# A change to a kernel

A Trainium2 kernel in raw Bass. Each change is traced through the code before it is run; then its result is given, and at the end why.

## The inputs

From the reference program:

~~~python
D_MODEL = 1024
BATCH = 1
SEQ = 256
DEPTH = 2
DEC_BATCH = 8
DEC_SEQ = 1
PAST_LEN = 1024
PAGE_SIZE = 128
N_EVEN = (DEPTH + 1) // 2
N_ODD = DEPTH // 2
H_A = 8
HD_A = 64
GDN_CONV = 4
GDN_CHUNK = 64
H_B = 8
DK_B = 64
DV_B = 64
HGRN_CHUNK = 32
H_C = 8
HD_C = 64
MOBA_BLOCK = 256
MOBA_TOPK = 3
MOBA_QBLOCK = 64
N_BUCKETS = 32
MAX_DISTANCE = 128
S5_GROUPS = 32
S5_GROUP_CH = 16
S5_STATE = 64
N_MEM = 256
MEM_H = 4
MEM_HD = 128
D_FF = 2816
FFN_CONV = 3
EPS = 1e-6
EV_IN = 4 * H_A * HD_A + 2 * H_A + H_B * (2 * DK_B + 2 * DV_B)
OD_IN = 3 * H_C * HD_C + S5_GROUPS * S5_GROUP_CH
EV_OUT = H_A * HD_A + H_B * DV_B
OD_OUT = H_C * HD_C + S5_GROUPS * S5_GROUP_CH
kernel_name = 'hybrid_gdn_hgrn2_moba_s5_decoder_step'
~~~

The reference program's inputs, by name, type and shape:

~~~text
x_prompt: float32 [1, 256, 1024]
x_sample: float32 [8, 1, 1024]
state_gdn_conv: float32 [1, 8, 3, 1536]
state_gdn: float32 [1, 8, 8, 64, 64]
state_hgrn: float32 [1, 8, 8, 64, 64]
cache_moba_k: float32 [1, 80, 128, 8, 64]
cache_moba_v: float32 [1, 80, 128, 8, 64]
state_s5_re: float32 [1, 8, 32, 64]
state_s5_im: float32 [1, 8, 32, 64]
cache_mem_k: float32 [2, 8, 256, 4, 128]
cache_mem_v: float32 [2, 8, 256, 4, 128]
state_ffn_conv: float32 [2, 8, 2, 2816]
page_table: int32 [8, 8]
mem_prompt: float32 [1, 256, 1024]
rel_bias: float32 [32, 8]
hgrn_lb_raw: float32 [3, 512]
norm_mix: float32 [2, 1024]
norm_mem: float32 [2, 1024]
norm_memkv: float32 [2, 1024]
norm_ffn: float32 [2, 1024]
mem_wq: float32 [2, 1024, 512]
mem_wkv: float32 [2, 1024, 1024]
mem_gq: float32 [2, 128]
mem_gk: float32 [2, 128]
mem_wo: float32 [2, 512, 1024]
ffn_w_gu: float32 [2, 1024, 5632]
ffn_conv_w: float32 [2, 3, 2816]
ffn_conv_b: float32 [2, 2816]
ffn_w_down: float32 [2, 2816, 1024]
ev_w_in: float32 [1, 1024, 4112]
ev_w_out: float32 [1, 1024, 1024]
gdn_conv_w: float32 [1, 4, 1536]
gdn_A_log: float32 [1, 8]
gdn_dt_bias: float32 [1, 8]
gdn_norm: float32 [1, 64]
hgrn_norm: float32 [1, 64]
od_w_in: float32 [1, 1024, 2048]
od_w_out: float32 [1, 1024, 1024]
moba_gq: float32 [1, 64]
moba_gk: float32 [1, 64]
s5_A_re: float32 [1, 32, 64]
s5_A_im: float32 [1, 32, 64]
s5_log_dt: float32 [1, 32]
s5_B_re: float32 [1, 32, 64, 16]
s5_B_im: float32 [1, 32, 64, 16]
s5_C_re: float32 [1, 32, 16, 64]
s5_C_im: float32 [1, 32, 16, 64]
s5_D: float32 [1, 32, 16]
s5_glu_w: float32 [1, 512, 1024]
~~~

## The kernel

This version passes the check below. Parts that the changes do not touch are left out, as marked.

~~~python
import math
from contextlib import ExitStack
import numpy as np
import concourse.bass as bass
from concourse import mybir
F32 = mybir.dt.float32
I32 = mybir.dt.int32
R32 = mybir.dt.float32r
ALU = mybir.AluOpType
ACT = mybir.ActivationFunctionType
AX = mybir.AxisListType.X
D = 1024
KC = D // 128
L = 256
NS = 8
T = L + NS
H = 8
HC = 4
HD = 64
# ... lines 20 to 50 left out
for _name, _w in [("ident", 128), ("ones", 128), ("bd", 128), ("neg", 128), ("i2", 64), ("lev", LEV * 64),
# ... lines 52 to 57 left out
def constants():
# ... lines 59 to 64 left out
    put("bd", (p[:, None] // 64 == p[None] // 64) * 1.0)
# ... lines 66 to 92 left out
def make_plan():
    order, slots, slot_of = [], [], {}
    used = [0]
    def lin(name, tiles, per_slot, cols, first=0, after=None):
        for m in range(first, tiles):
            if m % per_slot == 0:
                slots.append(("w", name, m // per_slot, cols, None))
            slot_of[(name, m)] = len(slots) - 1
            order.append(("lin", name, m))
            slots[-1] = slots[-1][:4] + (("lin", name, m),)
            if after:
                after(m)
    def stream(name, i, cols, last):
# ... lines 106 to 108 left out
        slots.append(("w" if name[0] == "c" else "page", name, i, cols, last))
        slot_of[(name, i)] = len(slots) - 1
    def memory(l):
        name = f"mem{l}"
        lin(f"memk{l}", 2, 2, 2048)
        order.append(("ss", "mem", l))
        lin(f"memk{l}", MH, 2, 2048, 2)
        lin(f"wq{l}", MH, 2, 2048, after=lambda m: order.append(("hn", f"memk{l}", m)))
        lin(f"memv{l}", 2, 2, 2048,
            after=lambda m: order.extend([("hn", f"memq{l}", 2 * m), ("hn", f"memq{l}", 2 * m + 1)]))
        lin(f"memv{l}", MH, 2, 2048, 2, after=lambda m: m == 2 and order.extend([("S", name, 0), ("S", name, 1)]))
        def samples(kind, short, g):
            for i in (2 * g, 2 * g + 1):
                stream(f"{kind}{l}", i, 2048, (short, name, g) if i % 2 else None)
            order.append((short, name, g))
        samples("ck", "sc", 0)
        order.extend([("PT", name, 0), ("S", name, 2), ("mvt", l, 0), ("mvt", l, 1), ("PT", name, 1)])
        samples("ck", "sc", 1)
        order.extend([("O", name, 0), ("S", name, 3), ("O", name, 1), ("PT", name, 2), ("pt", name, 0)])
        samples("cv", "so", 0)
        samples("cv", "so", 1)
        order.extend([("O", name, 2), ("PT", name, 3), ("sx", name), ("O", name, 3)])
        lin(f"wo{l}", KC, 4, 2048)
    def attend(name, n, between):
        for i in range(n + 2):
            if i < n:
                order.append(("S", name, i))
            between(i, 0)
            if 0 <= i - 1 < n:
                order.append(("PT", name, i - 1))
            between(i, 1)
            if 0 <= i - 2 < n:
                order.append(("O", name, i - 2))
    def ffn(l):
        lin(f"gu{l}", 2 * FT, 2, 2048, after=lambda m: m or order.append(("ss", "ffn", l)))
        lin(f"down{l}", KC, 1, SLOTW)
    order.append(("ab",))
    order.append(("ss", "mix", 0))
    lin("ev_in_a", 4, 2, 2048)
    lin("ev_in_a", 8, 2, 2048, 4, lambda m: order.append(("hn", "l2", m - 4)))
    order.append(("gc",))
    lin("ev_in_a", 12, 2, 2048, 8, lambda m: order.append(("hn", "l2", m - 4)))
    lin("ev_in_a", 16, 2, 2048, 12, lambda m: order.extend([(n, m - 12) for n in ("bcB", "bcG", "bcL", "gr")]))
    for t in range(NCH):
        order.extend([("trk", t), ("trv", t)])
    G4 = [(t, par) for t in range(NCH) for par in range(2)]
    for g in G4:
        order.append(("KK", g))
    for g in G4:
        order.append(("X1", g))
    for l in range(1, LEV):
        for g in G4:
            order.append(("T1", l, g))
        for g in G4:
            order.append(("Z", l, g))
    for n, t in (("TL", 0), ("WL", 1)):
        for g in G4:
            order.append((n, g))
        order.extend([("QK", (t, par)) for par in range(2)])
    lin("ev_in_b", 1, 2, 2048)
    order.append(("u", 0))
    lin("ev_in_b", 2, 2, 2048, 1)
    order.extend([("o", 0, 0), ("o", 0, 1), ("S", "gdn", 0)])
    lin("ev_in_b", 3, 2, 2048, 2)
    order.extend([("ks", 0), ("ks", 1)])
    lin("ev_in_b", 4, 2, 2048, 3)
    order.extend([("u", 1), ("o", 1, 0), ("o", 1, 1), ("S", "gdn", 1)])
    lin("ev_in_b", 8, 2, 2048, 4)
    for i in range(HC):
        order.append(("su", "gdn", i))
# ... lines 179 to 186 stand in the diff
        order.append(("att", g))
    for k in range(L // HCK):
        order.append(("kv", k))
    for t in range(NCH):
        order.extend([("half", 2 * t), ("half", 2 * t + 1), ("ho", (t, 0)), ("ho", (t, 1))])
    for c in (0, 2):
        order.extend([("half", 4 + c // 2), ("hn", "hgrn", c), ("hn", "hgrn", c + 1)])
    order.extend([("half", 6), ("half", 7)])
    lin("ev_out", 4, 2, 2048)
    order.append(("ss", "memkv", 0))
    lin("ev_out", KC, 2, 2048, 4)
    for i in range(HC):
        order.append(("su", "hgrn", i))
    memory(0)
    ffn(0)
    def key_pages(i):
        for n in (2 * i, 2 * i + 1):
            stream("pk", n, 2048, ("sc", "moba", n // 4) if n % 4 == 3 else None)
        if n % 4 == 3:
            order.append(("sc", "moba", n // 4))
    def inputs(m):
        if m == 0:
            order.append(("ss", "mix", 1))
        if m == 2:
            order.extend([("bx",), ("bs", 0), ("bs", 1)])
        if 2 <= m < 10:
            order.append(("hn", "moba", m - 2))
        if m >= 9 and m % 2:
            key_pages((m - 9) // 2)
    lin("od_in", 16, 2, 2048, after=inputs)
    order.extend([("vt", 0), ("vt", 1)])
    def pages(i, part):
        if part:
            return
        if i == 0:
            order.append(("self",))
        if i < 4:
            key_pages(4 + i)
        if i == 4:
            order.extend([("s5ab", 0), ("s5ab", 1), ("s5k",)])
        if i == 5:
            order.extend([("s5s", j) for j in range(4)])
        if i == 7:
            order.extend([("pt", "moba", j) for j in range(4)])
        if i == 8:
            order.extend([("s5x", 0), ("s5x", 1)])
    attend("moba", H, pages)
    for n in range(0, NT, 2):
        for m in (n, n + 1):
            stream("pv", m, 2048, ("so", "moba", m // 4) if m % 4 == 3 else None)
        if m % 4 == 3:
            order.append(("so", "moba", m // 4))
        if n + 2 < NT:
            order.extend([("s5x", n + 2), ("s5x", n + 3)])
        if n % 4 == 0 and n:
            order.append(("s5y", n // 4 - 1))
    order.extend([("s5y", 3), ("sx", "moba")])
    lin("glu", 8, 4, 2048)
    lin("od_out", 4, 2, 2048)
    order.append(("ss", "memkv", 1))
    lin("od_out", KC, 2, 2048, 4)
    memory(1)
    ffn(1)
    return order, slots, slot_of
def build(nc, A):
    order, slots, slot_of = make_plan()
# ... lines 253 to 256 left out
    for k in order:
        if k[0] == "hn":
# ... lines 259 to 262 left out
    for s, (kind, _, _, _, _) in enumerate(slots):
        seen[s % SLOTS] += 16 * (4 if kind == "page" else 1)
        slot_value.append(seen[s % SLOTS])
    with ExitStack() as ctx:
# ... lines 267 to 275 left out
        def bank(key):
            return banks[no[key] % NBANK]
# ... lines 278 to 323 left out
        ident, ones, bd = cst("ident"), cst("ones"), cst("bd")
# ... lines 325 to 333 left out
        psum_full = sem("psum_full")
# ... lines 335 to 337 left out
        (con_in, vec_in, x_in, pages_in, hist_in, memx_in, sgs_in, shs_in, fh_in, s5_in, bias_in) = [
            sem(n) for n in ("con_in", "vec_in", "x_in", "pages_in", "hist_in", "memx_in", "sgs_in", "shs_in",
# ... lines 340 to 352 left out
        fk_ready, lf_ready, dec_ready, exp_ready, hg_dve, hg_pool, att_zero, hq_ready = [
            sem(n) for n in ("fk_ready", "lf_ready", "dec_ready", "exp_ready", "hg_dve", "hg_pool", "att_zero", "hq_ready")]
# ... lines 355 to 367 left out
        def full(eng, key):
            eng.wait_ge(psum_full, no[key] + 1)
# ... lines 370 to 429 left out
        qfs, e = place(e, HC, NS)
        qks, e = place(e, HC, NS)
# ... lines 432 to 440 left out
        shs, _ = place(0, HC, NS, HD)
# ... lines 442 to 538 left out
                               for at in range(4 * i, 4 * i + 4)]
                if s >= SLOTS:
                    last = slots[s - SLOTS][4]
                    if last[0] == "used":
                        sp.wait_ge(pages_used, last[1])
                    else:
                        full(sp, last)
                dst = ring[:, s % SLOTS, 0:w]
                if kind == "w":
                    sp.dma_start(dst, A[name][i]).then_inc(ring_full[s % SLOTS], 16)
                    continue
                pool = A["pool_k"] if name == "pk" else A["pool_v"]
                for j, page in enumerate(numbers):
                    sp.dma_start(dst[:, 512 * j:512 * (j + 1)].unsqueeze(1),
                                 pool[bass.ds(page, 1)].rearrange("a p n -> p a n")).then_inc(ring_full[s % SLOTS], 16)
        @block.gpsimd
        def _(pool):
            step = Steps(pool, pool_step)
            stores = [0]
            def store(dst, src, done=None):
                pool.dma_start(dst, src).then_inc(done or stored, 16)
                if not done:
                    stores[0] += 1
            step(nc.gpsimd.memset(rmask, 1.0))
            nc.gpsimd.memset(rmask.rearrange("p (k c) -> p k c", c=HCK)[:, :, 0:1], 0.0).then_inc(pads_ready, 1)
            nc.gpsimd.memset(zqkv[:, :, 0:3], 0.0).then_inc(pads_ready, 1)
            pool.dma_start(ch[:, :, :], A["gconv"]).then_inc(hist_in, 16)
            pool.wait_ge(hist_in, 16)
            drained(pool, ("lin", "ev_in_a", 11))
            nc.gpsimd.tensor_copy(cvo[:, :, 0:3], zqkv[:, :, 256:259])
            nc.gpsimd.tensor_copy(cvo[:, :, 3:19], ch[:, :, 8:24])
            nc.gpsimd.tensor_copy(cvo[:, :, 19:27], zqkv[:, :, 259:267]).then_inc(cvo_ready, 1)
            pool.wait_ge(cvo_ready, 1)
            store(A["o_gconv"], cvo[:, :, :])
            pool.wait_ge(con2_in, 16)
            nc.gpsimd.tensor_copy(xt.rearrange("p g (n k) -> p (g n) k", n=4),
                                  cst("i2", 64).unsqueeze(1).broadcast_to([128, 16, 64])).then_inc(xt_clear, 1)
            full(pool, ("ss", "mix", 0))
            pool.wait_ge(xt_clear, 1)
            nc.gpsimd.memset(xw[64:128], 0.0).then_inc(xt_clear, 1)
            pool.wait_ge(xt_clear, 2)
            for gi, g in enumerate(G4):
                drained(pool, ("Z", LEV - 1, g))
                nc.gpsimd.tensor_copy(block_of(xw, gi, 1, 1), half_of(xt, gi, 1)).then_inc(xt_wide, 1)
            full(pool, ("TL", G4[3]))
            pool.dma_start(sgs, A["sgs"]).then_inc(sgs_in, 16)
            drained(pool, ("S", "gdn", NCH - 1))
            store(A["o_gdn"], sg[:, :, :])
            pool.wait_ge(sgs_in, 16)
            pool.wait_ge(w_ready, 1)
            nc.gpsimd.tensor_tensor(sgs, sgs, egc[:, :, 1:9].unsqueeze(3).broadcast_to([128, HC, NS, HD]),
                                    ALU.mult).then_inc(sdec_ready, 1)
            pool.wait_ge(sst_ready, 4)
            pool.dma_start(A["o_sgs"], sgs).then_inc(sgs_out, 16)
            pool.wait_ge(sgs_out, 16)
            full(pool, ("sO", "gdn"))
            pool.dma_start(shs, A["shs"]).then_inc(shs_in, 16)
            nc.gpsimd.memset(attb, 0.0).then_inc(att_zero, 1)
            for m in range(4):
                drained(pool, ("lin", "ev_in_b", m))
            pool.wait_ge(exp_ready, 4)
            pool.wait_ge(fk_ready, HC)
            nc.gpsimd.tensor_copy(fl, qin[:, :, HCK - 1::HCK]).then_inc(hg_pool, 1)
# ... lines 602 to 608 stand in the diff
            full(pool, ("ho", G4[3]))
            drained(pool, ("lin", "ev_in_b", 11))
            nc.gpsimd.tensor_tensor(hws2, cst("i2", 64).unsqueeze(1).unsqueeze(1).broadcast_to([128, HC, NS, HD]),
                                    zi[:, :, L:T].unsqueeze(3).broadcast_to([128, HC, NS, HD]),
                                    ALU.mult).then_inc(w_ready, 1)
            drained(pool, ("kv", 7))
            store(A["o_hgrn"], SH[0], hg_stored)
            def memory_io(l):
                if l == 0:
                    pool.wait_ge(sst_ready, 8)
                    store(A["o_shs"], shs, hg_stored)
                else:
                    full(pool, ("sx", "moba"))
                    pool.dma_start(h[:, :, 0:NM], A["memx"]).then_inc(memx_in, 16)
                pool.wait_ge(hn_done, hn_no[(f"memk{l}", MH - 1)] + 1)
                store(A["o_memk"][l], mk, mem_stored)
                drained(pool, ("lin", f"memv{l}", MH - 1))
                store(A["o_memv"][l], mv, mem_stored)
            def ffn_rows(l):
                full(pool, ("lin", f"wo{l}", KC - 1))
                nc.gpsimd.memset(gb[:, :, 0:2], 0.0).then_inc(fpads, 1)
                pool.dma_start(fh, A["fh"][l]).then_inc(fh_in, 16)
                pool.wait_ge(fh_in, 16 * (l + 1))
                for i in range(FT + 2):
                    if i < FT:
                        drained(pool, ("lin", f"gu{l}", 2 * i))
                        nc.gpsimd.tensor_copy(fo[:, i, 0:2], gb[:, i % 3, 2 + L - 2:2 + L])
                        nc.gpsimd.tensor_copy(fo[:, i, 10:18], gb[:, i % 3, 2 + L:2 + T]).then_inc(fcopy_done, 1)
                    if i >= 2:
                        pool.wait_ge(ah_ready, l * FT + i - 1)
                        nc.gpsimd.tensor_tensor(act_lo[:, i - 2, :], act_[:, i - 2, :],
                                                act_hi[:, i - 2, :].bitcast(F32), ALU.subtract).then_inc(al_ready, 1)
                nc.gpsimd.tensor_copy(fo[:, :, 2:10], fh[:, :, 8:16]).then_inc(fcopy_done, 1)
                pool.wait_ge(fcopy_done, (FT + 1) * (l + 1))
                store(A["o_ffn"][l], fo, ffn_stored)
            memory_io(0)
            ffn_rows(0)
            full(pool, ("ss", "mix", 1))
            pool.dma_start(s5b, A["s5b"]).then_inc(s5_in, 16)
            pool.dma_start(s5c, A["s5c"]).then_inc(s5_in, 16)
            pool.wait_ge(ffn_stored, 16)
            pool.dma_start(s5bt, A["s5bt"]).then_inc(s5_in, 16)
            drained(pool, ("bx",))
            pool.dma_start(A["bias_x"], bxs).then_inc(bx_stored, 16)
            full(pool, ("lin", "od_in", 15))
            pool.dma_start(s5h, A["s5h"]).then_inc(s5h_in, 16)
            pool.wait_ge(hn_done, hn_no[("moba", 7)] + 1)
            store(A["o_k"], zo[:, 4:8, :], kv_stored)
            drained(pool, ("lin", "od_in", 11))
            store(A["o_v"], zo[:, 8:12, :], kv_stored)
            for i in range(NT // 2):
                pool.wait_ge(s5_g, 4 * (i + 1))
                nc.gpsimd.tensor_copy(hl[:, :, 2 * i:2 * i + 2],
                                      gg[:, i % 2, :, :, LS - 1].rearrange("p n q -> p q n")).then_inc(s5_end, 1)
            pool.wait_ge(s5_hs, 3)
            store(A["o_s5"], s5o[:, :, :, :])
            memory_io(1)
            ffn_rows(1)
            drained(pool, ("lin", "down1", KC - 1))
            store(A["y"], x[:, :, :])
            for s_, n in ((stored, stores[0]), (hg_stored, 2), (mem_stored, 4), (ffn_stored, 2), (kv_stored, 2)):
                pool.wait_ge(s_, 16 * n)
        @block.scalar
        def _(act):
# ... lines 673 to 678 left out
            def f(out, in_, func, **k):
                if func in (ACT.Ln, ACT.Exp):
                    log_exp_tables()
                elif func not in (ACT.Copy, ACT.Square, ACT.Identity):
                    table[0] = ""
                return nc.scalar.activation(out, in_, func, **k)
            def norm(i):
# ... lines 686 to 690 left out
                if seen["hn"]:
                    act.wait_ge(hr_ready, seen["hn"])
# ... lines 693 to 697 left out
            seen = {"hn": 0, "norm": 0}
# ... lines 699 to 709 left out
            def hn_square(name, i, w, src):
                if i >= 2:
                    full(act, ("hn", name, i - 2))
                f(hsq[:, (hn_no[(name, 0)] + i) % 2, 0:w], src, ACT.Square).then_inc(hsq_ready, 1)
            def hn_roots(name, i, w, mean):
                first = hn_no[(name, 0)] + i
                log_exp_tables()
                full(act, ("hn", name, i + 1))
# ... lines 718 to 720 left out
                for m in range(2):
                    key = ("hn", name, i + m)
                    drain(f(lnb[:, m, 0:w], bank(key)[:, 0:w], ACT.Ln, scale=mean, bias=epsc), key)
                for m in range(2):
                    j = first + m
                    drained(act, ("hn", name, i + m))
# ... lines 727 to 729 left out
                seen["hn"] = first + 2
# ... lines 731 to 841 left out
            def so_copy(name):
                copy_out(("sO", name), oT[:, :, L:T], bank(("sO", name))[:, 0:32].rearrange("p (c s) -> p c s", c=HC))
            def in_b(m):
                key = ("lin", "ev_in_b", m)
# ... lines 846 to 849 left out
                elif m < 8:
                    f(zf[:, m - 4, :], b, ACT.Sigmoid)
                    drain(f(zk[:, m - 4, :], b, ACT.Sigmoid, scale=-1.0), key)
                elif m < 12:
# ... lines 854 to 874 left out
            so_copy("gdn")
# ... lines 876 to 882 left out
            def out_rows(name):
                def src(i):
                    drained(act, ("sO", name))
                    return oT[:, i, :]
                return src
            headnorm("gdn", HC, T, 1.0 / HD, out_rows("gdn"), lambda i: in_b(12 + i))
# ... lines 889 to 896 left out
            headnorm("hgrn", HC, T, 1.0 / HD, out_rows("hgrn"))
# ... lines 898 to 1057 left out
                f(ygl[:, c, :], tmpy[:, c, :], ACT.Gelu_apprx_tanh).then_inc(s5_gl2, 1)
            drained(act, ("sx", "moba"))
            for c in range(HC):
                key = ("lin", "glu", 2 * c + 1)
                full(act, key)
                if c >= 2:
                    drained(act, ("lin", "glu", 2 * (c - 2)))
                drain(f(tmp[:, c % 2, :], bank(key)[:, 0:T], ACT.Sigmoid), key)
            memory_norm(1)
            squares("od_out")
            memory(1)
            ffn(1)
        @block.tensor
        def _(pe):
            at = [0]
            def begin(key):
                assert order[at[0]] == key, (order[at[0]], key)
                if at[0] >= NBANK:
                    pe.wait_ge(psum_free[at[0] % NBANK], at[0] // NBANK)
                return bank(key)
            def end(ins):
                ins.then_inc(psum_full, 1)
                at[0] += 1
            def mm(out, lhsT, rhs, start=True, stop=True):
                return nc.tensor.matmul(out, lhsT, rhs, start=start, stop=stop, skip_group_check=True)
            def tr(out, in_):
                return nc.tensor.transpose(out, in_, ident)
            def norm(i):
                kind, l = norms[i]
                w = NM if kind == "memkv" else T
                b = begin(("ss", kind, l))
                total = {"memkv": mh[:, 0, :], "ffn": square_of(0)}.get(kind, sq[:, 0, 0:w])
                pe.wait_ge(sum_ready, i + 1)
                end(mm(b[:, 0:w], ones, total))
            def hready(i):
                n = hnorms.index(norms[i])
                return lambda k: pe.wait_ge(h_ready, KC * n + k + 1)
            def open_(key):
                assert at[0] <= no[key] < at[0] + NBANK
                if no[key] >= NBANK:
                    pe.wait_ge(psum_free[no[key] % NBANK], no[key] // NBANK)
                return bank(key)
            def close(ins, key):
                assert order[at[0]] == key
                end(ins)
            def slot(name, i):
                n = slot_of[(name, i)]
                pe.wait_ge(ring_full[n % SLOTS], slot_value[n])
                return ring[:, n % SLOTS, :]
            def slot_done(ins, name, i):
                last = slots[slot_of[(name, i)]][4]
                if last[0] == "used":
                    ins.then_inc(pages_used, 1)
                else:
                    close(ins, last)
            def lin(name, m, kc, per_slot, src, w, ready=None):
                b = begin(("lin", name, m))
                s = slot_of[(name, m)]
                if m % per_slot == 0:
                    pe.wait_ge(ring_full[s % SLOTS], slot_value[s])
                for k in range(kc):
                    if ready and m == 0:
                        ready(k)
# ... lines 1121 to 1126 stand in the diff
                pe.wait_ge(ring_full[s % SLOTS], slot_value[s])
                for k in range(KC):
                    beside(k)
                    o = ((m % 2) * KC + k) * 128
                    ins = mm(b[:, 0:T], ring[:, s % SLOTS, o:o + 128], src[:, k, 0:T], k == 0, k == KC - 1)
                close(ins, ("lin", name, m))
            def out_half(m, k):
                b = open_(("half", m)) if k == 0 else bank(("half", m))
                s = slot_of[("ev_out", m)]
                if k == 0:
                    pe.wait_ge(ring_full[s % SLOTS], slot_value[s])
                o = ((m % 2) * KC + k) * 128
                ins = mm(b[:, 0:T], ring[:, s % SLOTS, o:o + 128], mix[:, k, 0:T], k == 0, k == 3)
                if k == 3:
                    close(ins, ("half", m))
            def half_product(name, m, k0, src, ready=None):
                b = open_(("lin", name, m)) if k0 == 0 else bank(("lin", name, m))
                s = slot_of[(name, m)]
                pe.wait_ge(ring_full[s % SLOTS], slot_value[s])
                for k in range(k0, k0 + 4):
                    if ready and m == 0:
                        ready(k)
                    o = ((m % 2) * KC + k) * 128
                    ins = mm(b[:, 0:T], ring[:, s % SLOTS, o:o + 128], src[:, k, 0:T], k == 0, k == KC - 1)
                if k0:
                    close(ins, ("lin", name, m))
            def lin3(name, m, kc, per_slot, hi, lo, ready):
                b = begin(("lin", name, m))
                s = slot_of[(name, m)]
                n = split_no[s]
                if m % per_slot == 0:
                    pe.wait_ge(wl_ready, n + 1)
                for k in range(kc):
                    if m == 0:
                        ready(k)
                    o = ((m % per_slot) * kc + k) * 128
                    wh, wl = w_hi[:, n % 2, o:o + 128], ring_r[:, s % SLOTS, o:o + 128]
                    mm(b[:, 0:T], wh, hi[:, k, :], k == 0, False)
                    mm(b[:, 0:T], wh, lo[:, k, :], False, False)
                    ins = mm(b[:, 0:T], wl, hi[:, k, :], False, k == kc - 1)
                end(ins)
            def hn(name, i, w, lhsT):
                j = hn_no[(name, i)]
                b = begin(("hn", name, i))
                pe.wait_ge(hsq_ready, j + 1)
                end(mm(b[:, 0:w], lhsT, hsq[:, j % 2, 0:w]))
            def transposes(key, srcs):
                b = begin(key)
                for j, v in enumerate(srcs):
                    ins = tr(b[:, 128 * j:128 * (j + 1)], v)
                end(ins)
            def attend(name, n, hd, q, k, vt, between):
                for i in range(n + 2):
                    if i < n:
                        head_scores(name, i, hd, q, k)
                    between(i, 0)
                    if 0 <= i - 1 < n:
                        head_turn(name, i - 1)
                    between(i, 1)
                    if 0 <= i - 2 < n:
                        head_values(name, i - 2, hd, vt)
            def head_scores(name, i, hd, q, k):
                b = begin(("S", name, i))
# ... lines 1190 to 1193 left out
                end(ins)
            def head_turn(name, i):
                pbuf, _ = att_buf[name]
                b = begin(("PT", name, i))
# ... lines 1198 to 1202 left out
                end(ins)
            def head_values(name, j, hd, vt):
                _, ptb = att_buf[name]
                b = begin(("O", name, j))
# ... lines 1207 to 1211 left out
                end(ins)
            def state_update(name, w2, n):
                pe.wait_ge(w_ready, n)
                for c in range(HC):
                    b = begin(("su", name, c))
                    end(mm(b[:, :], bd, w2[:, c, :, :].rearrange("p s v -> p (s v)")))
            def gdn_out(j):
                if j == 0:
                    pe.wait_ge(sst_ready, 4)
                    open_(("sO", "gdn"))
                b = bank(("sO", "gdn"))
                for c, s in (divmod(2 * j, NS), divmod(2 * j + 1, NS)):
                    for p in range(2):
                        ps = slice(64 * p, 64 * p + 64)
                        ins = mm(b[ps, c * NS + s:c * NS + s + 1], sgs[ps, c, s, :], qkv[ps, c, L + s:L + s + 1])
                if j == 15:
                    close(ins, ("sO", "gdn"))
            b = begin(("ab",))
# ... lines 1230 to 1233 left out
            end(ins)
            pe.wait_ge(con_in, 16)
            norm(0)
            def gate_columns():
                b = begin(("gc",))
# ... lines 1239 to 1241 left out
                end(ins)
            def gate_rows_out(c):
# ... lines 1244 to 1247 left out
                for name, r, w in (("bcB", 0, T), ("bcG", 2, T), ("bcL", 3, L)):
                    b = begin((name, c))
                    end(mm(b[:, 0:w], cst("selc", i=c, p=8), gs[0:8, r, 0:w]))
                b = begin(("gr", c))
                for p in range(2):
                    ins = mm(b[:, p * L:(p + 1) * L], cst("selh", i=2 * c + p, p=8), gs[0:8, 4, 0:L])
                end(ins)
            for m in range(16):
                lin("ev_in_a", m, KC, 2, h, T)
                if 4 <= m < 12:
                    hn("l2", m - 4, T, bd)
# ... lines 1259 to 1267 left out
            def head_products(name, v, t):
                ts = slice(t * 128, (t + 1) * 128)
                b = [open_((name, (t, p))) for p in range(2)]
                for c in range(HC):
                    for p in range(2):
                        ps = slice(64 * p, 64 * p + 64)
                        ins = mm(b[p][:, c * 128:(c + 1) * 128], kn[ps, c, ts], v[ps, c, ts])
                        if c == HC - 1:
                            close(ins, (name, (t, p)))
            def blk(v, gi, c):
                return v[:, gi, c * 128:(c + 1) * 128]
            rows = [slice(0, 64), slice(64, 128)]
# ... lines 1280 to 1283 left out
            for gi, g in enumerate(G4):
                b = begin(("X1", g))
# ... lines 1286 to 1289 left out
                end(ins)
            for l in range(1, LEV):
                for gi, g in enumerate(G4):
                    b = begin(("T1", l, g))
# ... lines 1294 to 1297 left out
                    end(ins)
                for gi, g in enumerate(G4):
                    b = begin(("Z", l, g))
# ... lines 1301 to 1307 left out
                    end(ins)
            for gi, g in enumerate(G4):
                b = begin(("TL", g))
                drained(pe, ("Z", LEV - 1, g))
                for c in range(HC):
                    ins = mm(b[rows[1], c * 64:(c + 1) * 64], sub(moff, gi, c, 0), sub(xx, gi, c, 0))
                end(ins)
            head_products("QK", qkv, 0)
            for gi, g in enumerate(G4):
                b = begin(("WL", g))
                drained(pe, ("TL", g))
                for c in range(HC):
                    ins = mm(b[rows[0], c * 64:(c + 1) * 64], sub(t1, gi, c, 1), sub(xt, gi, c, 1))
                end(ins)
            head_products("QK", qkv, 1)
            pe.wait_ge(h_normed, 1)
            lin("ev_in_b", 0, KC, 2, h, T)
            pe.wait_ge(xt_wide, 4)
            for g in G4:
                drained(pe, ("WL", g))
            for t in range(NCH):
                ts = slice(t * 128, (t + 1) * 128)
                if t:
                    drained(pe, ("S", "gdn", t - 1))
                    b = [open_(("ks", p)) for p in range(2)]
                    for c in range(HC):
                        for p in range(2):
                            ps = slice(64 * p, 64 * p + 64)
                            ins = mm(b[p][:, c * 64:(c + 1) * 64], bk[ps, c, ts], sg[ps, c, :])
                            if c == HC - 1:
                                close(ins, ("ks", p))
                    lin("ev_in_b", 3, KC, 2, h, T)
                    drained(pe, ("ks", 1))
                b = begin(("u", t))
                for hh_ in range(H):
                    cs = slice(hh_ * 64, (hh_ + 1) * 64)
                    ins = mm(b[:, cs], blk(xw, 2 * t + hh_ % 2, hh_ // 2), (rhst if t else vbtok[:, 0, :])[:, cs])
                end(ins)
                if t == 0:
                    lin("ev_in_b", 1, KC, 2, h, T)
                drained(pe, ("u", t))
                for p in range(2):
                    drained(pe, ("QK", (t, p)))
                b = [open_(("o", t, p)) for p in range(2)]
                pp = [(p, slice(64 * p, 64 * p + 64)) for p in range(2)]
                for c in range(HC):
                    cs = slice(c * 128, (c + 1) * 128)
                    if t:
                        for p, ps in pp:
                            mm(b[p][ps, cs], sg[ps, c, :], qe[ps, c, ts], True, False)
                    for p, ps in pp:
                        hh_ = 2 * c + p
                        ins = mm(b[p][ps, cs], utok[:, hh_ * 64:(hh_ + 1) * 64], blk(qkd, 2 * t + p, c), t == 0, True)
                        if c == HC - 1:
                            close(ins, ("o", t, p))
                b = begin(("S", "gdn", t))
                for hh_ in range(H):
                    ps, cs = slice(64 * (hh_ % 2), 64 * (hh_ % 2) + 64), slice(hh_ * 64, (hh_ + 1) * 64)
                    ins = mm(b[ps, (hh_ // 2) * 64:(hh_ // 2 + 1) * 64], ketok[:, t, cs], utok[:, cs])
                end(ins)
                if t == 0:
                    lin("ev_in_b", 2, KC, 2, h, T)
            for m in range(4, 8):
                lin("ev_in_b", m, KC, 2, h, T)
            state_update("gdn", ws2, 2)
# ... lines 1373 to 1391 stand in the diff
                ts = slice(t * 128, (t + 1) * 128)
                transposes(("htk", t), [ko[:, c, ts] for c in range(HC)])
                drained(pe, ("lin", "ev_in_b", 11))
                transposes(("htv", t), [zi[:, c, ts] for c in range(HC)])
            for t in range(NCH):
                ts = slice(t * 128, (t + 1) * 128)
                b = [open_(("att", (t, p))) for p in range(2)]
                for c in range(HC):
                    for p in range(2):
                        ps = slice(64 * p, 64 * p + 64)
                        ins = mm(b[p][:, c * 128:(c + 1) * 128], kx[ps, c, ts], qx[ps, c, ts])
                        if c == HC - 1:
                            close(ins, ("att", (t, p)))
            for t in range(NCH):
                drained(pe, ("htk", t))
                drained(pe, ("htv", t))
            for k in range(L // HCK):
                t, r = k // 4, k % 4
                rs_ = slice(32 * r, 32 * r + 32)
                b = begin(("kv", k))
                for hh_ in range(H):
                    ps, cs = slice(64 * (hh_ % 2), 64 * (hh_ % 2) + 64), slice(hh_ * 64, (hh_ + 1) * 64)
                    ins = mm(b[ps, (hh_ // 2) * 64:(hh_ // 2 + 1) * 64], hkt[rs_, t, cs], hvt[rs_, t, cs])
                end(ins)
            for t in range(NCH):
                drained(pe, ("kv", 4 * t + 2))
                b = [open_(("ho", (t, p))) for p in range(2)]
                pp = [(p, slice(64 * p, 64 * p + 64)) for p in range(2)]
                for p in range(2):
                    drained(pe, ("att", (t, p)))
                if t == 0:
                    pe.wait_ge(mix_ready, 4)
                for c in range(HC):
                    for k in (2 * c, 2 * c + 1):
                        out_half(2 * t + k // 4, k % 4)
                    for p, ps in pp:
                        hh_ = 2 * c + p
                        mm(b[p][ps, c * 128:(c + 1) * 128], hvt[:, t, hh_ * 64:(hh_ + 1) * 64],
                           blk(attb, 2 * t + p, c), True, False)
                    for r in range(4):
                        k = 4 * t + r
                        if k:
                            for p, ps in pp:
                                ins = mm(b[p][ps, c * 128 + 32 * r:c * 128 + 32 * r + 32], SH[k][ps, c, :],
                                         qin[ps, c, 32 * k:32 * k + 32], False, r == 3)
                                if (c, r) == (HC - 1, 3):
                                    close(ins, ("ho", (t, p)))
            for c in range(HC):
                if c % 2 == 0:
                    for k in range(4):
                        out_half(4 + c // 2, k)
                hn("hgrn", c, T, bd)
            for m in (6, 7):
                for k in range(4):
                    out_half(m, k)
            for m in range(KC):
                if m == 4:
                    norm(norms.index(("memkv", 0)))
                b = begin(("lin", "ev_out", m))
                s = slot_of[("ev_out", m)]
                for k in range(4, KC):
                    if m == 0:
# ... lines 1454 to 1456 left out
                end(ins)
            state_update("hgrn", hws2, 3)
            def memory(l):
# ... lines 1460 to 1464 left out
                for m in range(MH):
                    lin(f"wq{l}", m, KC, 2, h, T, hready(i + 1))
                    hn(f"memk{l}", m, NM, ones)
                for m in range(2):
                    lin(f"memv{l}", m, KC, 2, mh, NM)
                    hn(f"memq{l}", 2 * m, T, ones)
                    hn(f"memq{l}", 2 * m + 1, T, ones)
                name = f"mem{l}"
                def keys(g):
                    b = open_(("sc", name, g))
# ... lines 1475 to 1502 left out
                b = begin(("pt", name, 0))
# ... lines 1504 to 1507 left out
                end(ins)
                drained(pe, ("pt", name, 0))
                for g in range(2):
                    b = open_(("so", name, g))
# ... lines 1512 to 1521 left out
                b = begin(("sx", name))
# ... lines 1523 to 1529 left out
                end(ins)
# ... lines 1531 to 1545 left out
            def key_pages(i):
# ... lines 1547 to 1550 left out
                b = open_(key) if i % 2 == 0 else bank(key)
# ... lines 1552 to 1559 left out
            for m in range(16):
# ... lines 1561 to 1563 left out
                if m == 2:
                    b = begin(("bx",))
                    pe.wait_ge(relb_ready, 2)
                    end(mm(b[0:8, :], relb[0:33, :], cst("hotx", 512, p=33)))
                    for i in range(2):
                        b = begin(("bs", i))
                        o = CON["hots"] + 512 * i
                        end(mm(b[:, :], relr, con[0:32, o:o + 512]))
                if 2 <= m < 10:
                    hn("moba", m - 2, T, bd)
# ... lines 1574 to 1582 left out
            def s5_matrices():
# ... lines 1584 to 1586 left out
                b = begin(("s5k",))
# ... lines 1588 to 1591 left out
                end(ins)
            def sample_inputs():
                for c in range(HC):
                    drained(pe, ("lin", "od_in", 12 + c))
                b4 = [open_(("s5s", j)) for j in range(4)]
                for c in range(HC):
                    for q in range(2):
                        o = (c * 2 + q) * NS
                        for j in range(4):
                            js = slice(32 * j, 32 * j + 32)
                            ins = mm(b4[j][:, o:o + NS], s5b[js, q, c, :], zo[js, 12 + c, L:T])
                            if (c, q) == (HC - 1, 1):
                                close(ins, ("s5s", j))
            def pages(i, part):
                if part:
                    return
                if i == 0:
                    b = begin(("self",))
# ... lines 1610 to 1614 left out
                    end(ins)
# ... lines 1616 to 1621 left out
                if i == 7:
                    for k in range(4):
                        b = begin(("pt", "moba", k))
# ... lines 1625 to 1628 left out
                        end(ins)
# ... lines 1630 to 1633 left out
            def y_pair(i):
                c, tiles = i // 2, (2 * i, 2 * i + 1)
                key = ("s5y", c)
                b = open_(key) if i % 2 == 0 else bank(key)
# ... lines 1638 to 1643 left out
                for n in tiles:
                    js = slice(32 * (n % 4), 32 * (n % 4) + 32)
# ... lines 1646 to 1657 left out
                if i % 2:
                    close(ins, key)
            def x_pair(i):
                c, pair = i // 2, (2 * i, 2 * i + 1)
                b = [open_(("s5x", n)) for n in pair]
                for q in range(2):
                    for w, f_ in ((s5ab, 0), (s5b, 1)):
                        for m, n in enumerate(pair):
                            js = slice(32 * (n % 4), 32 * (n % 4) + 32)
                            ins = mm(b[m][:, q * LS:(q + 1) * LS], w[js, q, c, :], zo[js, 12 + c, f_:L:2],
                                     f_ == 0, f_ == 1)
                            if q == 1 and f_ == 1:
                                close(ins, ("s5x", n))
# ... lines 1671 to 1673 left out
            for n in range(0, NT, 2):
                key = ("so", "moba", n // 4)
                b = open_(key) if n % 4 == 0 else bank(key)
# ... lines 1677 to 1691 left out
            b = begin(("sx", "moba"))
# ... lines 1693 to 1695 left out
            for p in range(2):
                ps = slice(64 * p, 64 * p + 64)
                for c in range(HC):
                    for g in range(2):
                        hh_ = 2 * c + p
                        mm(b[ps, 8 * c + 4 * g:8 * c + 4 * g + 4], osm[:, g, 64 * hh_:64 * hh_ + 64],
                           sel2[:, 0, g, 4 * hh_:4 * hh_ + 4])
                ins = mm(b[ps, 32:64], ones[:, 0:64],
                         sel2[:, 1].rearrange("p g (c b j) -> p b c g j", c=HC, b=2)[:, p])
            end(ins)
# ... lines 1706 to 1724 left out
        def _(dve):
# ... lines 1726 to 1745 left out
            def sum_square(i, m):
# ... lines 1747 to 1758 left out
                elif kind == "ffn":
# ... lines 1760 to 1891 left out
            def gate_decays():
# ... lines 1893 to 1895 left out
                for t in range(NCH):
                    ts = slice(t * 128, (t + 1) * 128)
# ... lines 1898 to 2002 left out
            full(dve, ("S", "gdn", 0))
            drain(V.tensor_copy(sg[:, :, :], bank(("S", "gdn", 0))[:, 0:256].rearrange("p (c v) -> p c v", c=HC)),
                  ("S", "gdn", 0))
# ... lines 2006 to 2010 left out
            full(dve, ("S", "gdn", 1))
            for c in range(HC):
                ins = stt(sg[:, c, :], sg[:, c, :], egc[:, c, 0:1], bank(("S", "gdn", 1))[:, c * 64:(c + 1) * 64],
                          ALU.mult, ALU.add)
            drain(ins, ("S", "gdn", 1))
# ... lines 2016 to 2037 left out
            for c in range(HC):
                drained(dve, ("lin", "ev_in_b", HC + c))
# ... lines 2040 to 2042 left out
            state_update("gdn", ws1, sgs, qkv[:, 4:8, :], 1)
# ... lines 2044 to 2053 left out
            for m in range(HC):
                drained(dve, ("lin", "ev_in_b", m))
# ... lines 2056 to 2058 left out
            tt(qfs, zq[:, :, L:T], zf[:, :, L:T], ALU.mult)
            tt(qks, zq[:, :, L:T], zk[:, :, L:T], ALU.mult).then_inc(hq_ready, 1)
            dve.wait_ge(zg_ready, 4)
            headnorm("gdn", HC, T, lambda i: oT[:, i, :], lambda i: col("gdn_norm"), lambda i: tmp[:, i % 2, :],
                     gated(zg, 0))
            drained(dve, ("lin", "ev_in_b", 11))
            full(dve, ("sO", "hgrn"))
            b = bank(("sO", "hgrn"))
            ob, pb = [b[:, 32 * i:32 * i + 32].rearrange("p (c s) -> p c s", c=HC) for i in range(2)]
            step(tt(qks, zi[:, :, L:T], pb, ALU.mult))
            drain(tt(oT[:, :, L:T], qks, ob, ALU.add), ("sO", "hgrn"))
# ... lines 2070 to 2093 left out
            headnorm("hgrn", HC, T, lambda i: oT[:, i, :], lambda i: col("hgrn_norm"), lambda i: tmp[:, i % 2, :],
# ... lines 2095 to 2111 left out
            state_update("hgrn", hws1, shs, zk, 2)
# ... lines 2113 to 2266 left out
            for c in range(HC):
                for p in range(2):
                    ps = slice(64 * p, 64 * p + 64)
                    ins = V.tensor_copy(qz[ps, c, :, 2 * c + p], zo[ps, c, L:T])
# ... lines 2271 to 2486 left out
def layout(i):
# ... lines 2488 to 2523 left out
    a["ev_in_b"] = stream(np.concatenate([hq, w[:, z + 528:z + 1040], w[:, z + 1040:]], 1), 2)
# ... lines 2525 to 2542 left out
    for n, k in (("sgs", "state_gdn"), ("shs", "state_hgrn")):
# ... lines 2544 to 2595 left out
~~~

## The check

Each version is built for the chip and then run in the instruction-level simulator with its race detector on. The run must end, and the outputs must be finite and agree with the reference within bounds. A version can fail by a data race, a semaphore race, a deadlock, NaN or inf, wrong values, a read of memory that it has not written, or a refusal by the build. The simulator fills memory that was never written with NaN and refuses most reads of bytes that still belong to an earlier tile. The race detector takes semaphore waits and drains, with what follows from them, as order. Queue order serves between TensorE's matmuls and transposes, except in the row-tile case below; on another engine it does not order a compute instruction's write after an earlier compute instruction's read, whatever the distance. It also counts as data races, when nothing orders them, two engines on one PSUM bank and 32-partition quadrant, reads included; two matmuls from different row tiles of one tiling mode into one bank and quadrant; and two Pool instructions in which different Q7 cores both read or both write the same 16 partitions, the cores being counted from each operand's start partition. A wait on an engine's compute instruction covers its earlier compute instructions. Most reads of SBUF or PSUM bytes last written under another tensor's name are refused, padding included.

## Change 1, to the kernel above

~~~diff
--- before.py
+++ after.py
@@ -179,8 +179,10 @@
     lin("ev_in_b", 11, 2, 2048, 8)
     order.append(("sO", "gdn"))
     lin("ev_in_b", 12, 2, 2048, 11)
-    lin("ev_in_b", 16, 2, 2048, 12, lambda m: order.append(("hn", "gdn", m - 12)))
+    lin("ev_in_b", 15, 2, 2048, 12, lambda m: order.append(("hn", "gdn", m - 12)))
     order.append(("sO", "hgrn"))
+    lin("ev_in_b", 16, 2, 2048, 15)
+    order.append(("hn", "gdn", 3))
     for t in range(NCH):
         order.extend([("htk", t), ("htv", t)])
     for g in G4:
@@ -602,7 +604,7 @@
             pool.wait_ge(hg_pool, 1)
             nc.gpsimd.tensor_tensor(ko, ko, zk[:, :, 0:L], ALU.mult).then_inc(hg_pool, 1)
             nc.gpsimd.tensor_tensor(qin, qin, zq[:, :, 0:L], ALU.mult).then_inc(hg_pool, 1)
-            full(pool, ("sO", "hgrn"))
+            full(pool, ("lin", "ev_in_b", 15))
             pool.dma_start(h[:, :, 0:NM], A["memx"]).then_inc(memx_in, 16)
             nc.gpsimd.tensor_tensor(shs, shs, zf[:, :, L:T].unsqueeze(3).broadcast_to([128, HC, NS, HD]),
                                     ALU.mult).then_inc(sdec_ready, 1)
@@ -1121,6 +1123,18 @@
                     o = ((m % per_slot) * kc + k) * 128
                     ins = mm(b[:, 0:w], ring[:, s % SLOTS, o:o + 128], src[:, k, 0:w], k == 0, k == kc - 1)
                 end(ins)
+            def hgrn_out(k):
+                if k == 0:
+                    pe.wait_ge(hq_ready, 1)
+                    pe.wait_ge(shs_in, 16)
+                    open_(("sO", "hgrn"))
+                b = bank(("sO", "hgrn"))
+                for c, s in [divmod(4 * k + i, NS) for i in range(4)]:
+                    for p in range(2):
+                        ps = slice(64 * p, 64 * p + 64)
+                        mm(b[ps, c * NS + s:c * NS + s + 1], shs[ps, c, s, :], qfs[ps, c, s:s + 1])
+                if k == KC - 1:
+                    close(mm(b[:, 32:64], bd, qks.rearrange("p c s -> p (c s)")), ("sO", "hgrn"))
             def lin_beside(name, m, src, beside):
                 b = open_(("lin", name, m))
                 s = slot_of[(name, m)]
@@ -1373,19 +1387,12 @@
             for m in range(8, 16):
                 if m in (10, 11):
                     lin_beside("ev_in_b", m, h, lambda k: gdn_out(8 * (m - 10) + k))
+                elif m == 15:
+                    lin_beside("ev_in_b", m, h, hgrn_out)
                 else:
                     lin("ev_in_b", m, KC, 2, h, T)
                 if m >= 12:
                     hn("gdn", m - 12, T, bd)
-            pe.wait_ge(hq_ready, 1)
-            pe.wait_ge(shs_in, 16)
-            b = begin(("sO", "hgrn"))
-            for c in range(HC):
-                for s in range(NS):
-                    for p in range(2):
-                        ps = slice(64 * p, 64 * p + 64)
-                        mm(b[ps, c * NS + s:c * NS + s + 1], shs[ps, c, s, :], qfs[ps, c, s:s + 1])
-            end(mm(b[:, 32:64], bd, qks.rearrange("p c s -> p (c s)")))
             pe.wait_ge(hg_dve, 2)
             pe.wait_ge(hg_pool, 3)
             for t in range(NCH):
~~~

### Trace

1. Hunks, in order.
 - Plan: `lin("ev_in_b", 16, ..., 12, ...)` becomes tiles 12 to 14 with `hn` 0 to 2, then `("sO", "hgrn")`, tile 15, `("hn", "gdn", 3)`. It touches order indices, banks, and the slot of tiles 14 and 15.
 - Pool: the wait `full(pool, ("sO", "hgrn"))` becomes `full(pool, ("lin", "ev_in_b", 15))`. It guards the DMA into `h` and the in-place multiply of `shs`.
 - TensorE: a new `hgrn_out(k)` reads `shs`, `qfs`, `qks`, `bd`, writes the sO bank, and holds the `hq_ready` and `shs_in` waits.
 - TensorE loop: m == 15 goes through `lin_beside` with `hgrn_out`. The separate block is removed, its two waits included.

2. Does the plan still match the ring? `lin(..., 15, 2, 2048, 12)` makes m = 12 append a slot, m = 13 share it, and m = 14 append a second one. The second call starts at m = 15; 15 % 2 is 1, so nothing is appended. `slot_of[("ev_in_b", 15)] = len(slots) - 1` is still the slot of tile 14, because only `order.append` ran between the calls. `slots[-1][:4] + (("lin", name, m),)` makes tile 15 its last user. The same DMA count and the same release key as before result.

3. Does TensorE close keys in plan order? Let S be the index of `("sO", "hgrn")`. The plan near it reads: sO gdn S-8, lin 11 S-7, lin 12 S-6, hn 0 S-5, lin 13 S-4, hn 1 S-3, lin 14 S-2, hn 2 S-1, sO hgrn S, lin 15 S+1, hn 3 S+2, htk 0 S+3.
 At m = 15, `lin_beside` opens lin 15 with at = S; `at[0] <= no[key] < at[0] + NBANK` holds for S+1. `beside(0)` opens sO at S. `beside(7)` runs before the eighth product and closes sO, with order[S] matching. Then `close(ins, ("lin", name, m))` finds order[S+1], and `hn("gdn", 3)` finds S+2. The assertions hold.

4. Are all 32 columns produced? k = 0 gives 4k+i = 0..3, so c = 0, s = 0..3. k = 3 gives 12..15, so c = 1, s = 4..7. k = 7 gives 28..31, so c = 3, s = 4..7. Two halves p each make the same 64 products as the removed loops, then the `bd` product into columns 32 to 63. The same bytes come out.

5. Can interleaving spoil accumulation? Lin 15 accumulates with start only at k = 0, in bank (S+1) % NBANK. The sO products each carry start and stop, in bank S % NBANK. The PSUM page of the Trainium skill states that `first_mm` clears bits only in the bank containing the output, so the sums of lin 15 keep their bits. Within sO every element is written once, and cleared bits do not disturb data already there.

6. Row tiles: p = 0 reads partitions 0 to 63 and writes output partitions 0 to 63; p = 1 uses 64 to 127 for both. Different row tiles therefore land in different quadrants. The full-array lin products in between go to another bank, and the closing `bd` product is a full-array one, as in the removed block. `gdn_out` has this shape beside tiles 10 and 11. No conflict arises.

7. Are the operands written before the earlier read? `hgrn_out(0)` keeps `pe.wait_ge(hq_ready, 1)` and `pe.wait_ge(shs_in, 16)`, ahead of any of its products. `qfs` is written just before `qks`, whose instruction carries `hq_ready`; a wait covers the earlier instruction. `shs` arrives by one DMA with a full 16. Both moved waits are accounted for.

8. Can the wait on `hq_ready` now close a cycle, since lin 15 and hn 3 stand behind it? VectorE prints, before the increment, waits on `ev_in_b` tiles 0 to 3 and 4 to 7, and the gdn state update. `dve.wait_ge(zg_ready, 4)` and `headnorm("gdn", ...)` come after the increment. So VectorE does not need tile 15 first, by the printed lines; lines 2044 to 2053 are left out. `shs_in` follows `full(pool, ("sO", "gdn"))`, closed at m = 11, after `sgs_out`, which depends on the gdn state only. No backward edge appears.

9. Bank reuse, taking eight banks, NBANK being left out: sO needs S-8, sO gdn, drained; tile 15 at the same index needed this before. Lin 15 needs lin 11 drained, by ScalarE's `in_b(11)`. Hn 3 now needs lin 12 drained, where it needed lin 11 before. ScalarE drains lin 12 in `in_b(12)`, the first callback of `headnorm("gdn", ...)`; roots of the second pair wait for hn 3. The callback takes i, so `in_b(12)` belongs with row 0; the exact body is left out. Every printed dependency has row 0 before that pair.
 Downstream, sO's bank is next taken by S+8, `("att", (0, 1))`, instead of S+10. That waits for VectorE's drain of sO, which needs the gdn headnorm, tile 11 and full sO, all earlier on TensorE. This closes too.

10. Pool now proceeds before hn 3. Its first write is the DMA into `h[:, :, 0:NM]`. The last printed reader of `h` there is the eighth product of tile 15, and `full` on lin 15 is met by its completion, with earlier products covered. Had the wait stayed on sO, that eighth product would still be reading; the changed line `full(pool, ("lin", "ev_in_b", 15))` closes exactly this.

11. Next, `shs` times `zf[:, :, L:T]` in place. TensorE's reads of `shs` end at sO, before lin 15. `zf` is written by ScalarE in tiles 4 to 7; VectorE drained those before `hq_ready`, and TensorE waited on it before lin 15 closed. The read stays ordered. VectorE also reads `zf` for `qfs`; against Pool's read of it that is no hazard. Later Pool steps have their own waits, such as `full(pool, ("ho", G4[3]))`.

12. VectorE's consumer: `full(dve, ("sO", "hgrn"))`, then it overwrites `qks` and writes `oT[:, :, L:T]`. The `bd` read of `qks` precedes that full. Could the gdn squares of `oT` still be running on ScalarE? VectorE reaches this line only after its gdn headnorm, which depends on hn 3 and so on the last square through `hsq_ready`. Sitting earlier in PSUM order does not move this write forward. Reads of the sO bank by VectorE run beside TensorE work in other banks.

13. Weighing: no fault is met in the printed lines. The riskiest new access is the DMA into `h` while tile 15 streams, closed by the new Pool wait on lin 15; second is hn 3's bank, now that of lin 12, resting partly on the unseen order inside ScalarE's headnorm. The forecast is that the build's assertions hold, the run ends, and values are unchanged.

Verdict before the run: it passes the check (chance of passing: 87 in 100).

### Result

The version passed the check. It also gave the right result on a Trainium2 chip.

## Why change 1 passed

A near version failed with a data race:

~~~text
RaceCondition: Single-core race (core 0)
WRITE(h) without proper synchronization with prior op READ(h) which is PE instruction #1087, but this WRITE is only synchronized with PE instructions through #1086. The current op is SDMA packets on SWDGE queue 0 (qPoolDynamic) engines 0,1,2,3,4,5,6,7,8,9,10,11,12,13,14,15 (#6 on engine 0).
Prior Instruction I-5247 :  PE Matmult out=[dt.float32@bank5_set:[[512, 128], [1, 264]]] in=[dt.float32@h_set+1848:[[2112, 128], [1, 264]], dt.float32@ring_set+10368:[[11264, 128], [1, 128]]] start_tensor_calc=False stop_tensor_calc=True tile_size=(128, 128) tile_position=(0, 0)  update:S[psum_full]++1
[cut]
~~~

From that version to this one:

~~~diff
--- before.py
+++ after.py
@@ -605,5 +605,5 @@
             nc.gpsimd.tensor_tensor(ko, ko, zk[:, :, 0:L], ALU.mult).then_inc(hg_pool, 1)
             nc.gpsimd.tensor_tensor(qin, qin, zq[:, :, 0:L], ALU.mult).then_inc(hg_pool, 1)
-            full(pool, ("sO", "hgrn"))
+            full(pool, ("lin", "ev_in_b", 15))
             pool.dma_start(h[:, :, 0:NM], A["memx"]).then_inc(memx_in, 16)
             nc.gpsimd.tensor_tensor(shs, shs, zf[:, :, L:T].unsqueeze(3).broadcast_to([128, HC, NS, HD]),
~~~

Before this change `("sO", "hgrn")` came after tile 15 on TensorE, so `full(pool, ("sO", "hgrn"))` covered every read of `h` by that tile. Now `lin_beside` calls `beside(k)` before each product of tile 15. At k = 7 `hgrn_out` closes sO, and only then does the eighth product read `src[:, 7, 0:T]`, with `h` as `src`. The old Pool wait would therefore be met one matmul too early for `pool.dma_start(h[:, :, 0:NM], A["memx"])`.

The passing version waits on `full(pool, ("lin", "ev_in_b", 15))`, whose increment sits on that eighth product.

The near version differs only in that line. Its message names READ(h) by PE #1087 against a DMA ordered only through #1086. The operand `h_set+1848` is 7 × 264, so k = 7, and `stop_tensor_calc=True` marks the last product. #1086 is likely the `bd` product that closes sO, the instruction just before it.

The rule comes from the code and the check: a wait on a compute instruction covers that instruction and earlier compute instructions on its engine, never a later one. The near version's run on a chip is not shown. The passing version also gave the right result on the chip.

The trace in hindsight. The forecast was right. Step 10 decided it: it named the DMA into `h`, the eighth product of tile 15 as its last reader, and predicted what the sO wait would leave open; the near version's message is that very pair.

The recounts agree: 64 sO products, sO at S, lin 15 at S+1, `att` (0, 1) at S+8.

Step 8 rested partly on left-out lines 2044 to 2053, step 9 on the unseen `NBANK` and the unseen headnorm body, and step 12 on that body too. The pass settles their doubts about a cycle and about `oT` for the simulator's run.

To carry over. When a product group is moved from after a matmul tile to between its products, check each wait on that group that also stood for the tile's reads: a wait on the group's last matmul does not cover the tile's products issued after it.
